# A change to a kernel

A Trainium2 kernel in Tile for eight cores. Each change is traced through the code before it is run; then its result is given, and at the end why.

## The inputs

From the reference program:

~~~python
D_MODEL = 1024
BATCH = 1
SEQ = 1024
DEPTH = 1
MEM_LEN = 256
DIFF_HEADS = 8
DIFF_HEAD_DIM = 64
DIFF_WIDTH = DIFF_HEADS * 2 * DIFF_HEAD_DIM
Q_BLOCK = 128
RET_HEADS = 4
RET_KEY_DIM = 128
RET_VAL_DIM = 256
RET_QK_WIDTH = RET_HEADS * RET_KEY_DIM
RET_WIDTH = RET_HEADS * RET_VAL_DIM
RET_CHUNK = 128
LRU_WIDTH = D_MODEL
LRU_BLOCKS = 8
LRU_BLOCK_W = LRU_WIDTH // LRU_BLOCKS
CONV_WIDTH = 4
LRU_C = 8.0
N_BRANCH = 3
XA_HEADS = 4
XA_HEAD_DIM = 128
XA_WIDTH = XA_HEADS * XA_HEAD_DIM
D_FF = 4 * D_MODEL
IN_WIDTHS = (DIFF_WIDTH, DIFF_WIDTH, DIFF_WIDTH, RET_QK_WIDTH, RET_QK_WIDTH, RET_WIDTH, RET_WIDTH, LRU_WIDTH, LRU_WIDTH, N_BRANCH * D_MODEL)
IN_COLS = 3 * DIFF_WIDTH + 2 * RET_QK_WIDTH + 2 * RET_WIDTH + 2 * LRU_WIDTH + N_BRANCH * D_MODEL
kernel_name = 'hybrid_diffattn_retention_rglru_gated'
~~~

The reference program's inputs, by name, type and shape, before any split over the cores:

~~~text
x: bfloat16 [1, 1024, 1024]
mem: bfloat16 [1, 256, 1024]
norm_mix: bfloat16 [1, 1024]
w_in: bfloat16 [1, 1024, 11264]
diff_lq1: bfloat16 [1, 64]
diff_lk1: bfloat16 [1, 64]
diff_lq2: bfloat16 [1, 64]
diff_lk2: bfloat16 [1, 64]
diff_subln: bfloat16 [1, 128]
lru_conv_w: bfloat16 [1, 4, 1, 1024]
lru_conv_b: bfloat16 [1, 1024]
lru_wa: bfloat16 [1, 8, 128, 128]
lru_ba: bfloat16 [1, 1024]
lru_wx: bfloat16 [1, 8, 128, 128]
lru_bx: bfloat16 [1, 1024]
lru_lambda: bfloat16 [1, 1024]
w_branch: bfloat16 [1, 3, 1024, 1024]
w_out: bfloat16 [1, 1024, 1024]
norm_xattn: bfloat16 [1, 1024]
norm_mem: bfloat16 [1, 1024]
xa_wq: bfloat16 [1, 1024, 512]
xa_wkv: bfloat16 [1, 1024, 1024]
xa_wo: bfloat16 [1, 512, 1024]
norm_mlp: bfloat16 [1, 1024]
mlp_w1: bfloat16 [1, 1024, 4096]
mlp_w2: bfloat16 [1, 4096, 1024]
norm_final: bfloat16 [1024]
~~~

## The kernel

This version passes the check below.

~~~python
from contextlib import ExitStack
import numpy as np
import concourse.bass as bass
import concourse.tile as tile
from concourse import mybir
from concourse.libnrt import PhysicalAddress, get_dma_mask_from_physical, logical_to_physical_core_id
from concourse.kernels.custom_comms.mesh import (
    tile_mesh_allgather_device,
    tile_mesh_alltoall_device,
)
BF = mybir.dt.bfloat16
HF = mybir.dt.float16
F32 = mybir.dt.float32
ACT = mybir.ActivationFunctionType
ALU = mybir.AluOpType
AX = mybir.AxisListType
ALL = ("core_a", "core_b", "hbm")
GROUPS = [list(range(8))]
S = 1024
D = 1024
KT = 8
P = 128
def input_shard_spec():
    return {
        "lru_conv_w": (None, None, None, ALL),
        "lru_conv_b": (None, ALL),
        "lru_wa": (None, ALL, None, None),
        "lru_wx": (None, ALL, None, None),
        "lru_ba": (None, ALL),
        "lru_bx": (None, ALL),
        "lru_lambda": (None, ALL),
        "xa_wkv": (None, None, ALL),
    }
def _tables():
    f = np.float32
    pos = np.arange(S, dtype=f)
    lin = np.linspace(0.0, 1.0, 64, dtype=f)
    angle = np.repeat((f(1.0) / np.power(f(10000.0), lin)).astype(f), 2)
    phase = (angle[:, None] * pos[None, :]).astype(f)
    cos, sin = np.cos(phase), np.sin(phase)
    rot = np.zeros((P, P), f)
    for i in range(64):
        rot[2 * i + 1, 2 * i] = -1.0
        rot[2 * i, 2 * i + 1] = 1.0
    ident = np.eye(P, dtype=f)
    r = np.arange(P)
    neg = np.where(r[None, :] > r[:, None], f(-30000.0), f(0.0)).astype(f)
    ia = np.zeros((P, 2, P), f)
    ma = np.zeros((P, 2, P), f)
    for h in range(2):
        for b in range(2):
            ia[b * 64:(b + 1) * 64, h, :] = ident[h * 64:(h + 1) * 64, :]
            ma[b * 64:(b + 1) * 64, h, :] = neg[h * 64:(h + 1) * 64, :]
    keep = (r[:, None] <= r[None, :]).astype(f)
    big = np.concatenate([cos, sin], axis=1)
    small = np.concatenate([ident, rot, ia.reshape(P, 256), ma.reshape(P, 256), keep], axis=1)
    logg = np.log(1.0 - np.exp2(-5.0 - np.arange(4, dtype=np.float64)))
    hv = np.zeros((8 * P, 8), f)
    for c in range(8):
        lg = logg[c // 2]
        m = np.arange(P)
        hv[c * P:(c + 1) * P, 0] = np.exp(-(m + 1) * lg) * 128.0 ** -0.5
        hv[c * P:(c + 1) * P, 1] = 4.0 * 1e-5 * np.exp(-2.0 * (m + 1) * lg)
        hv[c * P:(c + 1) * P, 2] = np.exp(128.0 * lg)
        hv[c * P:(c + 1) * P, 3] = np.exp((127 - m) * lg) * 128.0 ** -0.5
        hv[c * P:(c + 1) * P, 4:8] = (c % 2) * np.exp(128.0 * np.arange(4) * lg)
    return big.astype(np.float16), small.astype(np.float16), hv
def kernel(tc: tile.TileContext, ins: dict, outs: list) -> None:
    nc = tc.nc
    v, a, pe, gp, sp = nc.vector, nc.scalar, nc.tensor, nc.gpsimd, nc.sync
    out = outs[0]
    big_np, small_np, hv_np = _tables()
    big_t = nc.inline_tensor(big_np, name="tab_big")
    small_t = nc.inline_tensor(small_np, name="tab_small")
    hv_t = nc.inline_tensor(hv_np, name="tab_hv")
    pid = nc.partition_id()
    par = pid % 2
    x_in, w_in = ins["x"], ins["w_in"]
    with (
        tc.sbuf_pool(name="const", bufs=1) as cp,
        tc.sbuf_pool(name="keep", bufs=1) as kp,
        tc.sbuf_pool(name="wts", bufs=1) as wp,
        tc.psum_pool(name="ps", bufs=1) as pp,
    ):
        p1 = ExitStack()
        ap = p1.enter_context(tc.sbuf_pool(name="p1", bufs=1))
        tp = ap
        ep = p1.enter_context(tc.sbuf_pool(name="early", bufs=1))
        def bank(dt=F32, shape=(P, 512)):
            return pp.tile(list(shape), dt, tag="m", bufs=4, name="m")
        wblk = {}
        base = dict(dq=0, dk=1024, dv=2048, rq=3072, rk=3584, rv0=4096, rv1=4096 + P, rg0=5120, rg1=5120 + P, lx=6144, ly=7168, g0=8192, g1=9216, g2=10240)
        def load_block(n):
            wblk[n] = ep.tile([P, KT, P], BF, tag="wblk", bufs=7, name="wblk")
            if n in ("rq", "rk"):
                off = (pid // 2) * P + base[n]
            elif n[:2] in ("rv", "rg"):
                off = (pid // 2) * (2 * P) + base[n]
            else:
                off = pid * P + base[n]
            src = w_in[0, :, bass.ds(off, P)].rearrange("(k p) c -> p k c", p=P)
            sp.dma_start(out=wblk[n][:], in_=src)
        small = cp.tile([P, 896], HF, name="small")
        ident = small[:, 0:128]
        rotm = small[:, 128:256]
        ia = small[:, 256:512].rearrange("p (h c) -> p h c", h=2)
        ma = small[:, 512:768].rearrange("p (h c) -> p h c", h=2)
        keep = small[:, 768:896]
        big = cp.tile([P, 2, 512], HF, name="big")
        hv = cp.tile([P, 8], F32, name="hv")
        ex = cp.tile([P, 1], F32, name="ex")
        v.memset(ex[:], -0.5)
        def rsq(o, i):
            gp.tensor_tensor(o, i, ex[:].to_broadcast(list(i.shape)), ALU.pow)
        vmix = cp.tile([8, P], BF, name="vmix")
        NR = 33
        vec = cp.tile([NR, P], BF, name="vec")
        xts = []
        def load_x(t):
            xr = tp.tile([P, D], BF, tag="w2k", bufs=8, name="xt")
            sp.dma_start(out=xr[:], in_=x_in[0, t * P:(t + 1) * P, :])
            xts.append(xr)
        load_x(0)
        load_x(1)
        sp.dma_start(out=small[:, 0:128], in_=small_t[:, 0:128])
        sp.dma_start(out=vmix[:], in_=ins["norm_mix"][0, :].rearrange("(k p) -> k p", p=P))
        load_x(2)
        load_x(3)
        load_block("lx")
        load_x(4)
        load_x(5)
        load_block("dq")
        load_x(6)
        load_x(7)
        for i, n in enumerate(["norm_xattn", "norm_mem", "norm_mlp"]):
            sp.dma_start(out=vec[8 * i:8 * i + 8, :], in_=ins[n][0, :].rearrange("(k p) -> k p", p=P))
        sp.dma_start(out=vec[24:28, :], in_=ins["lru_conv_w"][0, :, 0, :])
        for i, n in enumerate(["lru_conv_b", "lru_ba", "lru_bx", "lru_lambda", "diff_subln"]):
            sp.dma_start(out=vec[28 + i:29 + i, :], in_=ins[n][0:1, :])
        load_block("dk")
        wax = ap.tile([P, 2, P], BF, name="wax")
        sp.dma_start(out=wax[:, 0], in_=ins["lru_wa"][0, 0, :, :])
        sp.dma_start(out=wax[:, 1], in_=ins["lru_wx"][0, 0, :, :])
        load_block("dv")
        sp.dma_start(out=small[:, 128:896], in_=small_t[:, 128:896])
        lam4 = cp.tile([P, 4, 64], BF, name="lam4")
        for i, n in enumerate(["diff_lq1", "diff_lk1", "diff_lq2", "diff_lk2"]):
            sp.dma_start(out=lam4[:, i, :], in_=ins[n][0, :].partition_broadcast(P))
        for n in ("rv0", "rv1", "ly", "rk", "rq", "rg0"):
            load_block(n)
        sp.dma_start(out=big[:], in_=big_t[:, :].rearrange("p (h s) -> p h s", h=2)[:, :, bass.ds(par * 512, 512)])
        sp.dma_start(out=hv[:], in_=hv_t[bass.ds(pid * P, P), :])
        load_block("rg1")
        memts = []
        for t in range(2):
            m = tp.tile([P, D], BF, tag="w2k", bufs=8, name=f"memt{t}")
            sp.dma_start(out=m[:], in_=ins["mem"][0, t * P:(t + 1) * P, :])
            memts.append(m)
        wkv = ep.tile([P, KT, P], BF, tag="wblk", bufs=7, name="wkv")
        sp.dma_start(out=wkv[:], in_=ins["xa_wkv"][0, :, :].rearrange("(k p) c -> p k c", p=P))
        for n in ("g2", "g1", "g0"):
            load_block(n)
        x_own = kp.tile([P, D], BF, name="x_own")
        sp.dma_start(out=x_own[:], in_=x_in[0, bass.ds(pid * P, P), :])
        late = []
        def chunk():
            if late:
                return late[0].pop(0) if late[0] else wp.tile([P, KT, 512], BF, tag="chunk", bufs=10, name="chunk")
            return wp.tile([P, KT, 512], BF, tag="chunk", bufs=10, name="chunk")
        def load_cols(w2d, c0):
            t = chunk()
            src = w2d[:, c0:c0 + 512].rearrange("(k p) c -> p k c", p=P)
            for k in range(KT):
                sp.dma_start(out=t[:, k], in_=src[:, k])
            return t
        def load_rows(w2d, r0):
            t = chunk()
            tv = t[:].rearrange("p k c -> p (k c)").rearrange("p (k c) -> p k c", k=4)
            src = w2d[r0:r0 + 512, :].rearrange("(k p) c -> p k c", p=P)
            for h in range(2):
                sp.dma_start(out=tv[:, 2 * h:2 * h + 2], in_=src[:, 2 * h:2 * h + 2])
            return tv
        br_w = {}
        for b in (2, 1, 0):
            for hf in range(2):
                br_w[b, hf] = load_cols(ins["w_branch"][0, b], 512 * hf)
        out_w = [load_cols(ins["w_out"][0], 512 * hf) for hf in range(2)]
        identb = cp.tile([P, P], BF, name="identb")
        v.tensor_copy(identb[:], ident)
        gmix = cp.tile([P, KT], F32, name="gmix")
        vp = bank(BF, (P, 48))
        pe.transpose(out=vp[:, 0:8], in_=vmix[:], identity=identb[0:8, 0:8])
        v.tensor_copy(gmix[:], vp[:, 0:8])
        def norm_diag(tiles, tag):
            n = len(tiles)
            ss = tp.tile([P, n], F32, tag="ss", bufs=3, name="ss")
            for j, src in enumerate(tiles):
                junk = tp.tile([P, D], HF, tag="xn", bufs=2, name="xn")
                if j % 2 == 0:
                    a.activation(junk[:], src[:], ACT.Square, accum_out=ss[:, j:j + 1])
                else:
                    v.scalar_tensor_tensor(junk[:], src[:], 1.0, src[:], ALU.mult, ALU.mult, accum_out=ss[:, j:j + 1])
            rs = tp.tile([P, n], F32, tag="rs", bufs=3, name="rs")
            gp.tensor_scalar(rs[:], ss[:], 1.0 / D, 1e-6, ALU.mult, ALU.add)
            rsq(rs[:], rs[:])
            return diag(rs) if tag == "x" else rs
        def diag(rs):
            n = rs.shape[1]
            dgs = tp.tile([P, n, P], HF, tag="w1k", bufs=4, name="dgs")
            for j in range(n):
                v.tensor_scalar(dgs[:, j], ident, rs[:, j:j + 1], None, ALU.mult)
            return dgs
        hT = ep.tile([P, KT, S], HF, name="hT")
        def x_half(hf, dgs):
            sl = slice(hf * 512, (hf + 1) * 512)
            for k in range(KT):
                ps = bank(F32, (P, 4, P))
                for j in range(4):
                    pe.matmul(ps[:, j], lhsT=xts[4 * hf + j][:, k * P:(k + 1) * P], rhs=dgs[:, j], start=True, stop=True)
                if k % 2 == 0:
                    a.activation(hT[:, k, sl], ps[:], ACT.Copy, scale=gmix[:, k:k + 1])
                else:
                    v.tensor_scalar(hT[:, k, sl], ps[:], gmix[:, k:k + 1], None, ALU.mult)
        def proj_fm(n, hf):
            ps = bank()
            for k in range(KT):
                pe.matmul(ps[:], lhsT=wblk[n][:, k], rhs=hT[:, k, hf * 512:(hf + 1) * 512], start=(k == 0), stop=(k == KT - 1))
            return ps
        def proj_rm(n, g4):
            ps = bank(F32, (P, 4, P))
            for j in range(4):
                t = g4 * 4 + j
                for k in range(KT):
                    pe.matmul(ps[:, j], lhsT=hT[:, k, t * P:(t + 1) * P], rhs=wblk[n][:, k], start=(k == 0), stop=(k == KT - 1))
            return ps
        acopy = lambda o, i: a.copy(o, i)
        vcopy = lambda o, i: v.tensor_copy(o, i)
        H = [slice(0, 512), slice(512, 1024)]
        oT0 = ap.tile([P, 8, P], HF, name="oT0")
        split8 = lambda t: t.rearrange("p (r c) -> p r c", r=8)
        rT = {b: kp.tile([P, 8, P], HF, name=f"rT{b}") for b in range(3)}
        flat = lambda t: t.rearrange("p a b -> p (a b)")
        vT = cp.tile([P, NR], F32, name="vT")
        g_mem = vT[:, 8:16]
        sc = cp.tile([P, 12], F32, name="sc")
        dcw = cp.tile([P, 4, P], HF, name="dcw")
        lp = cp.tile([P, 2, 64], F32, name="lp")
        lm = cp.tile([P, 8], F32, name="lm")
        nlam = lm[:, 5:6]
        sub8 = cp.tile([P, 1], F32, name="sub8")
        def small_vectors():
            vp = bank(BF, (P, 48))
            pe.transpose(out=vp[:, 0:NR], in_=vec[:, :], identity=identb[0:NR, 0:NR])
            v.tensor_copy(vT[:], vp[:, 0:NR])
            lamv = vT[:, 31:32]
            v.tensor_scalar(sc[:, 0:1], lamv, -1.0, None, ALU.mult)
            v.tensor_tensor(sc[:, 1:2], lamv, sc[:, 0:1], ALU.min)
            a.activation(sc[:, 2:3], sc[:, 1:2], ACT.Exp)
            a.activation(sc[:, 3:4], sc[:, 2:3], ACT.Ln, bias=1.0)
            v.tensor_scalar(sc[:, 4:5], sc[:, 0:1], 0.0, None, ALU.max)
            v.tensor_tensor(sc[:, 5:6], sc[:, 4:5], sc[:, 3:4], ALU.add)
            v.tensor_scalar(sc[:, 6:7], sc[:, 5:6], 4.0, None, ALU.mult)
            v.tensor_scalar(sc[:, 7:8], sc[:, 5:6], -4.0, None, ALU.mult)
            v.tensor_scalar(sc[:, 8:10], vT[:, 29:31], 0.5, None, ALU.mult)
            for j in range(4):
                v.tensor_scalar(dcw[:, j], ident, vT[:, 24 + j:25 + j], None, ALU.mult)
            v.tensor_scalar(sub8[:], vT[:, 32:33], 0.8 * 128.0 ** 0.5, None, ALU.mult)
            v.tensor_tensor(lp[:], lam4[:, 0::2, :], lam4[:, 1::2, :], ALU.mult)
            v.tensor_reduce(lm[:, 0:2], lp[:], AX.X, ALU.add)
            a.activation(lm[:, 2:4], lm[:, 0:2], ACT.Exp)
            v.tensor_tensor(lm[:, 4:5], lm[:, 3:4], lm[:, 2:3], ALU.subtract)
            v.tensor_scalar(lm[:, 5:6], lm[:, 4:5], -0.2, None, ALU.add)
        lxp = ap.tile([P, S + 4], HF, tag="lxp", name="lxp")
        v.memset(lxp[:, 0:4], 0.0)
        xc = ap.tile([P, S], HF, tag="xc", name="xc")
        tr = ap.tile([P, S], F32, name="tr")
        ti = ap.tile([P, S], HF, tag="ti", name="ti")
        aa = ap.tile([P, S], F32, name="aa")
        m2 = ap.tile([P, S], F32, tag="a5", name="m2")
        ixc = ap.tile([P, S], HF, tag="a4", name="ixc")
        hh = ap.tile([P, S], HF, name="hh")
        m3 = ap.tile([P, S], HF, tag="rgt", name="m3")
        def lru_in(hf):
            v.tensor_copy(lxp[:, 4 + hf * 512:4 + (hf + 1) * 512], proj_fm("lx", hf)[:])
        def lru_conv(hf):
            ps = bank()
            for j in range(4):
                pe.matmul(ps[:], lhsT=dcw[:, j], rhs=lxp[:, 1 + j + hf * 512:1 + j + (hf + 1) * 512], start=(j == 0), stop=(j == 3))
            a.activation(xc[:, H[hf]], ps[:], ACT.Identity, bias=vT[:, 28:29])
        def lru_gates():
            for gi in range(2):
                for hf in range(2):
                    ps = bank()
                    pe.matmul(ps[:], lhsT=wax[:, gi], rhs=xc[:, H[hf]], start=True, stop=True)
                    a.activation((tr, ti)[gi][:, H[hf]], ps[:], ACT.Tanh, bias=sc[:, 8 + gi:9 + gi], scale=0.5)
            a.activation(aa[:], tr[:], ACT.Exp, bias=sc[:, 7:8], scale=sc[:, 7:8])
            a.activation(tr[:], tr[:], ACT.Tanh, bias=sc[:, 6:7], scale=sc[:, 6:7])
            v.scalar_tensor_tensor(ixc[:], ti[:], 1.0, xc[:], ALU.add, ALU.mult)
            v.tensor_tensor(m2[:], aa[:], aa[:], ALU.mult)
            v.scalar_tensor_tensor(m2[:], m2[:], 1.0, tr[:], ALU.add, ALU.mult)
            a.activation(m3[:], m2[:], ACT.Sqrt, scale=0.25)
            v.tensor_tensor(ixc[:], m3[:], ixc[:], ALU.mult)
            v.tensor_tensor_scan(hh[:], aa[:], ixc[:], 0.0, ALU.mult, ALU.add)
        def lru_y():
            pss = [proj_fm("ly", hf) for hf in range(2)]
            gy = ap.tile([P, S], HF, tag="lxp", name="gy")
            for hf in range(2):
                a.activation(gy[:, H[hf]], pss[hf][:], ACT.Gelu_apprx_tanh)
            v.tensor_tensor(gy[:], hh[:], gy[:], ALU.mult)
            tile_mesh_alltoall_device(tc, rT[2][:], split8(gy[:]), replica_groups=GROUPS)
        dq = ap.tile([P, S], HF, name="dq")
        dk = ap.tile([P, S], HF, name="dk")
        dv = ap.tile([P, 8, P], HF, name="dv")
        s0 = ap.tile([P, 8], F32, name="s0")
        att = {}
        def att_q(hf):
            a.activation(dq[:, H[hf]], proj_fm("dq", hf)[:], ACT.Copy, scale=0.125)
        def att_k(hf):
            v.tensor_copy(dk[:, H[hf]], proj_fm("dk", hf)[:])
        def att_v(g4):
            a.copy(dv[:, g4 * 4:g4 * 4 + 4], proj_rm("dv", g4)[:])
        def att_s(i):
            n = (i + 1) * P
            if i < 4:
                one = pp.tile([P, 2, 512], F32, tag="s", bufs=2, name="s")
                sps = [one[:, 0], one[:, 1]]
            else:
                sps = [pp.tile([P, 1024], F32, tag="s", bufs=2, name="s")[:] for _ in range(2)]
            for b0 in range(0, n, 512):
                b1 = min(b0 + 512, n)
                for c in range(2):
                    r0 = slice(64 * c, 64 * c + 64)
                    pe.matmul(sps[c][:, b0:b1], lhsT=dq[r0, i * P:(i + 1) * P], rhs=dk[r0, b0:b1], start=True, stop=b1 < n)
            for h in range(2):
                for c in range(2):
                    r0 = slice(64 * c, 64 * c + 64)
                    pe.matmul(sps[c][:, n - P:n], lhsT=ia[r0, h], rhs=ma[r0, h], start=False, stop=(h == 1))
            nm = tp.tile([P, 2], F32, tag="nm", bufs=4, name="nm")
            if i < 4:
                v.tensor_reduce(nm[:], one[:, :, 0:n], AX.X, ALU.max, negate=True)
            pr, sums = [], []
            for c in range(2):
                if i >= 4:
                    v.tensor_reduce(nm[:, c:c + 1], sps[c][:, 0:n], AX.X, ALU.max, negate=True)
                pb = tp.tile([P, 1024], HF, tag="w2k", bufs=8, name="pb")
                sm = s0[:, i:i + 1] if c == 0 else tp.tile([P, 1], F32, tag="sm", bufs=2, name="sm")[:]
                a.activation(pb[:, 0:n], sps[c][:, 0:n], ACT.Exp, bias=nm[:, c:c + 1], accum_out=sm)
                pr.append(pb)
                sums.append(sm)
            att[i] = pr, sums
        def att_d(i):
            pr, sums = att[i]
            rc = tp.tile([P, 2], F32, tag="rc", bufs=2, name="rc")
            v.reciprocal(rc[:, 0:1], sums[1])
            v.tensor_scalar(rc[:, 1:2], sums[0], rc[:, 0:1], nlam, ALU.mult, ALU.mult)
            dg = tp.tile([P, P], HF, tag="dg", bufs=2, name="dg")
            v.tensor_scalar(dg[:], ident, rc[:, 1:2], None, ALU.mult)
            att[i] = pr, dg
        def att_t(i):
            pr, dg = att[i]
            aT = tp.tile([P, 8, P], HF, tag="xn", bufs=2, name="aT")
            for b0 in range(0, i + 1, 4):
                b1 = min(b0 + 4, i + 1)
                ps = bank(F32, (P, 4, P))
                for kb in range(b0, b1):
                    pe.matmul(ps[:, kb - b0], lhsT=pr[0][:, kb * P:(kb + 1) * P], rhs=ident, start=True, stop=False)
                    pe.matmul(ps[:, kb - b0], lhsT=pr[1][:, kb * P:(kb + 1) * P], rhs=dg[:], start=False, stop=True)
                (acopy if b0 else vcopy)(aT[:, b0:b1], ps[:, 0:b1 - b0])
            att[i] = aT
        def att_o(i):
            g4, j4 = divmod(i, 4)
            if j4 == 0:
                att["po"] = pp.tile([P, 4, P], F32, tag="m", bufs=4, name="po")
            po, aT = att["po"], att[i]
            for kb in range(i + 1):
                pe.matmul(po[:, j4], lhsT=aT[:, kb], rhs=dv[:, kb], start=(kb == 0), stop=(kb == i))
            if j4 < 3:
                return
            ob = tp.tile([P, 4, P], F32, tag="f2k", bufs=2, name="ob")
            a.copy(ob[:], po[:])
            att["ob", g4] = ob
        def att_m(g4):
            ob = att["ob", g4]
            sq = tp.tile([P, 4, P], F32, tag="f2k", bufs=2, name="sq")
            st = tp.tile([P, 12], F32, tag="st", bufs=2, name="st")
            v.tensor_tensor(sq[:], ob[:], ob[:], ALU.mult)
            v.tensor_reduce(st[:, 0:4], sq[:], AX.X, ALU.add)
            sl = s0[:, g4 * 4:g4 * 4 + 4]
            v.scalar_tensor_tensor(st[:, 4:8], sl, 128.0 * 1e-5, sl, ALU.mult, ALU.mult)
            v.tensor_tensor(st[:, 8:12], st[:, 0:4], st[:, 4:8], ALU.add)
            rsq(st[:, 8:12], st[:, 8:12])
            att["n", g4] = ob, st
        def att_n(g4):
            ob, st = att["n", g4]
            on = tp.tile([P, 4, P], HF, tag="w1k", bufs=4, name="on")
            for j in range(4):
                v.tensor_scalar(on[:, j], ob[:, j], st[:, 8 + j:9 + j], None, ALU.mult)
            att["on", g4] = on
        def att_f(g4):
            on = att["on", g4]
            pt = bank(HF, (P, 4, P))
            for j in range(4):
                pe.transpose(out=pt[:, j], in_=on[:, j], identity=ident)
            a.activation(oT0[:, g4 * 4:g4 * 4 + 4], pt[:], ACT.Copy, scale=sub8[:])
            if g4 == 1:
                tile_mesh_alltoall_device(tc, rT[0][:], oT0[:], replica_groups=GROUPS)
        rv = ap.tile([P, 4, 2 * P], HF, name="rv")
        bst = ap.tile([P, 4, 6], F32, name="bst")
        ret = {}
        own = lambda k: hT[:, k, bass.ds(par * 512, 512)]
        def proj_own(n):
            ps = bank()
            for k in range(KT):
                pe.matmul(ps[:], lhsT=wblk[n][:, k], rhs=own(k), start=(k == 0), stop=(k == KT - 1))
            return ps
        def ret_qk(i):
            if not ret:
                ret["qk"] = ap.tile([P, 4, 512], HF, tag="tr", name="qk")
            acopy(ret["qk"][:, i], proj_own(("rq", "rk")[i])[:])
        def ret_v(g):
            ps = bank(F32, (P, 2, 2 * P))
            for j in range(2):
                for b in range(2):
                    for k in range(KT):
                        pe.matmul(ps[:, j, b * P:(b + 1) * P], lhsT=hT[:, k, bass.ds(par * 512 + (2 * g + j) * P, P)], rhs=wblk[f"rv{b}"][:, k], start=(k == 0), stop=(k == KT - 1))
            a.copy(rv[:, 2 * g:2 * g + 2], ps[:])
        def ret_rot(i):
            qk = ret["qk"]
            ps = bank()
            pe.matmul(ps[:], lhsT=rotm, rhs=qk[:, i], start=True, stop=True)
            t1 = tp.tile([P, 512], HF, tag="w1k", bufs=4, name="rt1")
            v.tensor_tensor(t1[:], ps[:], big[:, 1], ALU.mult)
            gp.tensor_tensor(qk[:, 2 + i], qk[:, i], big[:, 0], ALU.mult)
            v.tensor_tensor(qk[:, 2 + i], qk[:, 2 + i], t1[:], ALU.add)
        def ret_kt():
            ret["kc"] = kc = ap.tile([P, 4, P], HF, tag="a4", name="kc")
            pt = bank(HF, (P, 4, P))
            for n in range(4):
                pe.transpose(out=pt[:, n], in_=ret["qk"][:, 3, n * P:(n + 1) * P], identity=ident)
            a.activation(kc[:], pt[:], ACT.Copy, scale=hv[:, 3:4])
            ret["u"] = ap.tile([P, 4, 2 * P], F32, tag="a5", name="u")
        def ret_kv(g):
            kc, u = ret["kc"], ret["u"]
            ps = bank(F32, (P, 2, 2 * P))
            for j in range(2):
                pe.matmul(ps[:, j], lhsT=kc[:, 2 * g + j], rhs=rv[:, 2 * g + j], start=True, stop=True)
            if g == 0:
                v.tensor_copy(u[:, 1], ps[:, 0])
                v.scalar_tensor_tensor(u[:, 2], u[:, 1], hv[:, 2:3], ps[:, 1], ALU.mult, ALU.add)
                return
            us = ap.tile([P, 2 * P], BF, name="us")
            v.scalar_tensor_tensor(u[:, 3], u[:, 2], hv[:, 2:3], ps[:, 0], ALU.mult, ALU.add)
            v.scalar_tensor_tensor(us[:], u[:, 3], hv[:, 2:3], ps[:, 1], ALU.mult, ALU.add)
            ret["ur"] = ur = ap.tile([P, 8, 2 * P], BF, tag="aa", name="ur")
            tile_mesh_allgather_device(tc, ur[:], us[:], "R p f -> S p R f", replica_groups=GROUPS)
        def ret_prev():
            u = ret["u"]
            ret["prev"] = prev = ap.tile([P, 4, 2 * P], BF, tag="xc", name="prev")
            first = ret["ur"][:, bass.ds((pid // 2) * 2, 1)].rearrange("p o f -> p (o f)")
            v.tensor_scalar(prev[:, 0], first, hv[:, 4:5], None, ALU.mult)
            for n in range(1, 4):
                v.scalar_tensor_tensor(prev[:, n], first, hv[:, 4 + n:5 + n], u[:, n], ALU.mult, ALU.add)
        def ret_g(b):
            if b == 0:
                ret["rgt"] = ap.tile([P, 2, 512], HF, tag="rgt", name="rgt")
                ret["sg"] = ap.tile([P, 4, 2, P], HF, tag="ti", name="sg")
            rgt, sg = ret["rgt"], ret["sg"]
            ps = proj_own(f"rg{b}")
            a.activation(rgt[:, b], ps[:], ACT.Tanh, scale=0.5)
            v.scalar_tensor_tensor(sg[:, :, b], rgt[:, b].rearrange("p (n c) -> p n c", n=4), 1.0, ps[:].rearrange("p (n c) -> p n c", n=4), ALU.add, ALU.mult)
        def ret_s():
            qk = ret["qk"]
            ps = bank(F32, (P, 4, P))
            sT = tp.tile([P, 4, P], BF, tag="w1k", bufs=4, name="sT")
            for j in range(4):
                c = slice(j * P, (j + 1) * P)
                pe.matmul(ps[:, j], lhsT=qk[:, 3, c], rhs=qk[:, 2, c], start=True, stop=True)
            v.scalar_tensor_tensor(sT[:], ps[:], hv[:, 0:1], keep.unsqueeze(1).to_broadcast([P, 4, P]), ALU.mult, ALU.mult)
            ret["sT"] = sT
        def ret_o(g):
            qk, sT, prev = ret["qk"], ret["sT"], ret["prev"]
            if g == 0:
                ret["o_r"] = ap.tile([P, 4, 2 * P], F32, tag="a5", name="o_r")
            o_r = ret["o_r"]
            po = bank(F32, (P, 2, 2 * P))
            for j in range(2):
                n = 2 * g + j
                pe.matmul(po[:, j], lhsT=sT[:, n], rhs=rv[:, n], start=True, stop=False)
                pe.matmul(po[:, j], lhsT=qk[:, 2, n * P:(n + 1) * P], rhs=prev[:, n], start=False, stop=True)
            a.copy(o_r[:, 2 * g:2 * g + 2], po[:])
        def ret_bst(g):
            for n in (2 * g, 2 * g + 1):
                v.bn_stats(bst[:, n], ret["o_r"][:, n])
        def ret_n(step):
            o_r = ret["o_r"]
            if step == 0:
                ret["mv"] = mv = ap.tile([P, 4, 2], F32, name="mv")
                for n in range(4):
                    v.bn_aggr(mv[:, n], bst[:, n])
                ret["rr"] = rr = ap.tile([P, 4], F32, name="rr")
                v.tensor_scalar(rr[:], mv[:, :, 1], 4.0, hv[:, 1:2], ALU.mult, ALU.add)
                rsq(rr[:], rr[:])
                ret["sgo"] = sgo = ap.tile([P, 8, 2, P], HF, tag="aa", name="sgo")
                gp.memset(sgo[:, bass.ds(4 - par * 4, 4)], 0.0)
                return
            mv, rr = ret["mv"], ret["rr"]
            ret["o_n"] = o_n = ap.tile([P, 4, 2, P], HF, tag="rgt", name="o_n")
            for n in range(4):
                v.tensor_scalar(o_n[:, n].rearrange("p b c -> p (b c)"), o_r[:, n], mv[:, n, 0:1], rr[:, n:n + 1], ALU.subtract, ALU.mult)
        def ret_f():
            pt = bank(HF, (P, 4, 2, P))
            for n in range(4):
                for b in range(2):
                    pe.transpose(out=pt[:, n, b], in_=ret["o_n"][:, n, b], identity=ident)
            sg, sgo = ret["sg"], ret["sgo"]
            v.tensor_tensor(sgo[:, bass.ds(par * 4, 4)], pt[:], sg[:], ALU.mult)
            ret["rT"] = ap.tile([P, 4, 2, 2 * P], HF, tag="rTw", name="rTw")
            tile_mesh_alltoall_device(tc, ret["rT"][:].rearrange("p a b f -> p (a b) f"), sgo[:].rearrange("p r b c -> p r (b c)"), replica_groups=GROUPS)
        def ret_rT():
            v.tensor_copy(rT[1][:].rearrange("p (a b) c -> p a (b c)", a=4).unsqueeze(2), ret["rT"][:, :, bass.ds(pid // 4, 1)])
        mgs = kp.tile([P, KT, P], HF, name="mgs")
        tg = {b: kp.tile([P, 8, P], HF, name=f"tg{b}") for b in range(3)}
        gsd = {}
        def gate(b, hf):
            if hf == 0:
                gsd[b] = tp.tile([P, S], HF, tag="w2k", bufs=8, name="gs")
            gs = gsd[b][:, H[hf]]
            a.activation(gs, proj_fm(f"g{b}", hf)[:], ACT.Tanh, scale=0.5)
            v.tensor_scalar(gs, gs, 0.5, 0.5, ALU.mult, ALU.add)
            if hf == 1:
                tile_mesh_alltoall_device(tc, tg[b][:], gsd[b][:].rearrange("p (r c) -> p r c", r=8), replica_groups=GROUPS)
        def branch(b, h):
            w = 2 if (b, h) == (0, 1) else 4
            for m0 in range(0, 4, w):
                ps = bank(F32, (P, w, P))
                for m in range(w):
                    for k in range(KT):
                        pe.matmul(ps[:, m], lhsT=br_w[b, h][:, k, (m0 + m) * P:(m0 + m + 1) * P], rhs=rT[b][:, k], start=(k == 0), stop=(k == KT - 1))
                sl = slice(4 * h + m0, 4 * h + m0 + w)
                if b == 2:
                    v.tensor_tensor(mgs[:, sl], tg[b][:, sl], ps[:], ALU.mult)
                else:
                    t = kp.tile([P, w, P], HF, tag="mgt", bufs=2, name="mgt")
                    v.tensor_tensor(t[:], tg[b][:, sl], ps[:], ALU.mult)
                    v.tensor_tensor(mgs[:, sl], mgs[:, sl], t[:], ALU.add)
        kva = kp.tile([P, 8, 256], HF, name="kva")
        mm = {}
        def mem_norm():
            mm["r"] = norm_diag(memts, "m")
            mm["h"] = [tp.tile([P, 4, 2 * P], HF, tag="w2k", bufs=8, name="hmT") for _ in range(2)]
        def mem_diag():
            mm["d"] = diag(mm["r"])
        def mem_t(q):
            for k2 in (2 * q,):
                ps = bank(F32, (P, 2, 2, P))
                for kk in range(2):
                    for t in range(2):
                        pe.matmul(ps[:, kk, t], lhsT=memts[t][:, (k2 + kk) * P:(k2 + kk + 1) * P], rhs=mm["d"][:, t], start=True, stop=True)
                for kk in range(2):
                    dst, g = mm["h"][(k2 + kk) // 4][:, (k2 + kk) % 4], g_mem[:, k2 + kk:k2 + kk + 1]
                    if kk and q < 2:
                        v.tensor_scalar(dst, ps[:, kk].rearrange("p a b -> p (a b)"), g, None, ALU.mult)
                    else:
                        a.activation(dst, ps[:, kk], ACT.Copy, scale=g)
        def mem_kv():
            hmTs = mm["h"]
            kvp = ap.tile([P, 256], HF, name="kvp")
            ps = bank()
            for k in range(KT):
                pe.matmul(ps[:, 0:256], lhsT=wkv[:, k], rhs=hmTs[k // 4][:, k % 4], start=(k == 0), stop=(k == KT - 1))
            for t in range(2):
                for k in range(KT):
                    pe.matmul(ps[:, 256 + t * P:256 + (t + 1) * P], lhsT=hmTs[k // 4][:, k % 4, t * P:(t + 1) * P], rhs=wkv[:, k], start=(k == 0), stop=(k == KT - 1))
            v.tensor_copy(kvp[:], ps[:, bass.ds((pid // 4) * 256, 256)])
            tile_mesh_allgather_device(tc, kva[:], kvp[:], "R p f -> S p R f", replica_groups=GROUPS)
        with tc.manual_schedule(engines={mybir.EngineType.PE, mybir.EngineType.Pool}):
            d0 = norm_diag(xts[0:4], "x")
            x_half(0, d0)
            d1 = norm_diag(xts[4:8], "x")
            lru_in(0)
            att_q(0)
            att_k(0)
            x_half(1, d1)
            lru_in(1)
            small_vectors()
            att_q(1)
            lru_conv(0)
            lru_conv(1)
            att_k(1)
            lru_gates()
            att_s(0)
            att_v(0)
            att_s(1)
            att_d(0)
            att_v(1)
            ret_v(0)
            att_t(0)
            att_d(1)
            ret_v(1)
            att_o(0)
            lru_y()
            att_t(1)
            att_s(2)
            ret_qk(1)
            att_o(1)
            ret_qk(0)
            mem_norm()
            att_d(2)
            att_t(2)
        with tc.manual_schedule(engines={mybir.EngineType.PE, mybir.EngineType.Pool, mybir.EngineType.DVE, mybir.EngineType.Activation}):
            att_s(3)
            ret_rot(1)
            mem_diag()
            att_d(3)
            ret_g(0)
            att_o(2)
            mem_t(0)
            ret_g(1)
            mem_t(1)
            att_t(3)
            att_s(4)
            att_d(4)
            gate(2, 0)
            gate(2, 1)
            att_o(3)
            ret_kt()
            att_t(4)
            att_s(5)
            ret_kv(0)
            att_d(5)
            ret_kv(1)
            gate(1, 0)
            ret_rot(0)
            att_o(4)
            att_t(5)
            att_s(6)
            att_m(0)
            mem_t(2)
            mem_t(3)
            ret_s()
            att_d(6)
            mem_kv()
            att_o(5)
            ret_prev()
            gate(1, 1)
            ret_o(0)
            ret_o(1)
            att_t(6)
            att_s(7)
            ret_bst(0)
            ret_bst(1)
            ret_n(0)
            att_n(0)
            att_d(7)
            gate(0, 0)
            att_o(6)
            att_f(0)
            gate(0, 1)
            att_t(7)
            ret_n(1)
            att_o(7)
            ret_f()
            att_m(1)
            branch(2, 0)
            att_n(1)
            ret_rT()
            branch(2, 1)
            att_f(1)
            branch(1, 0)
            branch(1, 1)
            branch(0, 0)
            branch(0, 1)
        p1.close()
        p2 = ExitStack()
        ap = tp = p2.enter_context(tc.sbuf_pool(name="p2", bufs=1, reuse_waits="tile"))
        lp2 = p2.enter_context(tc.sbuf_pool(name="late", bufs=1, reuse_waits="tile"))
        late.append([lp2.tile([P, KT, 512], BF, name=f"late{i}") for i in range(5)])
        wq_w = load_cols(ins["xa_wq"][0], 0)
        wo_w = load_rows(ins["xa_wo"][0], 0)
        w1_w = [load_cols(ins["mlp_w1"][0], 512 * j) for j in range(8)]
        w2_w = {}
        for hf in range(2):
            for q in range(4):
                w2_w[hf, q] = load_cols(ins["mlp_w2"][0, q * 1024:(q + 1) * 1024, :], 512 * hf)
        gfin = ap.tile([P, D], BF, name="gfin")
        sp.dma_start(out=gfin[:], in_=ins["norm_final"][:].partition_broadcast(P))
        ones = ap.tile([P, 1], BF, name="ones")
        v.memset(ones[:], 1.0)
        def fm(acc, w, rhs, ks, ms, start, stop):
            for m in ms:
                for k in ks:
                    pe.matmul(acc[:, m], lhsT=w(k, m), rhs=rhs[:, k], start=start and k == ks[0] and m == ms[0], stop=stop and k == ks[-1] and m == ms[-1])
        LO, HI = range(4), range(4, 8)
        col = lambda t: (lambda k, m: t[:, k, (m % 4) * P:(m % 4 + 1) * P])
        def gain_evac(dst, src, half, g):
            m = half * 4
            v.tensor_tensor(dst[:, m:m + 2], src[:, 0:2], g[:, m:m + 2].unsqueeze(2).to_broadcast([P, 2, P]), ALU.mult)
            for i in (2, 3):
                a.activation(dst[:, m + i], src[:, i], ACT.Copy, scale=g[:, m + i:m + i + 1])
        def sumsq(xT, nm, c=1.0):
            sq = ap.tile([P, KT, P], BF, tag="sqb", bufs=1, name="sqb")
            for h in range(2):
                a.activation(sq[:, 4 * h:4 * h + 4], xT[h][:], ACT.Square)
            ps = bank()
            ms = ap.tile([P, 1], F32, name=nm)
            def fin():
                for k in range(KT):
                    pe.matmul(ps[:, 0:1], lhsT=sq[:, k], rhs=ones[:], start=(k == 0), stop=(k == KT - 1))
                v.tensor_scalar(ms[:], ps[:, 0:1], c / D, 1e-6 * c, ALU.mult, ALU.add)
                return ms
            return fin
        with tc.manual_schedule(engines={mybir.EngineType.PE, mybir.EngineType.Pool}):
            xT = [pp.tile([P, 4, P], F32, tag="s", bufs=2, name="xT") for _ in range(2)]
            for m in range(KT):
                pe.matmul(xT[m // 4][:, m % 4], lhsT=x_own[:, m * P:(m + 1) * P], rhs=identb[:], start=(m % 4 == 0), stop=False)
            for h in range(2):
                fm(xT[h], col(out_w[h]), mgs, LO, LO, False, False)
            hx = ap.tile([P, KT, P], HF, name="hx")
            for h in range(2):
                fm(xT[h], col(out_w[h]), mgs, HI, LO, False, True)
                gain_evac(hx, xT[h], h, vT[:, 0:8])
            ss1 = sumsq(xT, "ss1", 128.0)
            qp = [bank(F32, (P, 2, P)) for _ in range(2)]
            for g in range(2):
                fm(qp[g], lambda k, m: wq_w[:, k, (2 * g + m) * P:(2 * g + m + 1) * P], hx, LO, range(2), True, False)
            qx = ap.tile([P, 4, P], HF, name="qx")
            for g in range(2):
                fm(qp[g], lambda k, m: wq_w[:, k, (2 * g + m) * P:(2 * g + m + 1) * P], hx, HI, range(2), False, True)
                if g == 0:
                    r1 = ap.tile([P, 1], F32, name="r1")
                    rsq(r1[:], ss1()[:])
                (acopy, vcopy)[g](qx[:, 2 * g:2 * g + 2], qp[g][:])
            x1T = ap.tile([P, KT, P], HF, name="x1T")
            for h in range(2):
                v.tensor_copy(x1T[:, 4 * h:4 * h + 4], xT[h][:])
            sx = [bank(F32, (P, 2, 256)) for _ in range(2)]
            for h in range(4):
                pe.matmul(sx[h // 2][:, h % 2], lhsT=qx[:, h], rhs=kva[:, h, 0:256], start=True, stop=True)
            nmx = ap.tile([P, 4], F32, name="nmx")
            bx = ap.tile([P, 4], F32, name="bx")
            px = ap.tile([P, 4, 256], HF, name="px")
            smx = ap.tile([P, 4], F32, name="smx")
            rsx = ap.tile([P, 4], F32, name="rsx")
            dgx = ap.tile([P, 4, P], HF, name="dgx")
            pxT = ap.tile([P, 8, P], HF, name="pxT")
            ox = ap.tile([P, 4, P], HF, name="ox")
            for h in range(4):
                sh = sx[h // 2][:, h % 2]
                if h % 2 == 0:
                    v.tensor_reduce(nmx[:, h:h + 2], sx[h // 2][:], AX.X, ALU.max, negate=True)
                    v.tensor_scalar(bx[:, h:h + 2], nmx[:, h:h + 2], r1[:], None, ALU.mult)
                a.activation(px[:, h], sh, ACT.Exp, bias=bx[:, h:h + 1], scale=r1[:], accum_out=smx[:, h:h + 1])
                v.reciprocal(rsx[:, h:h + 1], smx[:, h:h + 1])
                v.tensor_scalar(dgx[:, h], ident, rsx[:, h:h + 1], None, ALU.mult)
            xT = [pp.tile([P, 4, P], F32, tag="s", bufs=2, name="xT") for _ in range(2)]
            for m in range(KT):
                pe.matmul(xT[m // 4][:, m % 4], lhsT=ident, rhs=x1T[:, m], start=(m % 4 == 0), stop=False)
            for g in range(2):
                pt = bank(F32, (P, 4, P))
                for h in (2 * g, 2 * g + 1):
                    for t in range(2):
                        pe.matmul(pt[:, (h % 2) * 2 + t], lhsT=px[:, h, t * P:(t + 1) * P], rhs=dgx[:, h], start=True, stop=True)
                a.copy(pxT[:, 4 * g:4 * g + 2], pt[:, 0:2])
                v.tensor_copy(pxT[:, 4 * g + 2:4 * g + 4], pt[:, 2:4])
            for g in range(2):
                po = bank(F32, (P, 2, P))
                for h in range(2):
                    for t in range(2):
                        pe.matmul(po[:, h], lhsT=kva[:, 4 + 2 * g + h, t * P:(t + 1) * P], rhs=pxT[:, (2 * g + h) * 2 + t], start=(t == 0), stop=(t == 1))
                (acopy, vcopy)[g](ox[:, 2 * g:2 * g + 2], po[:])
            hf_ = ap.tile([P, KT, P], HF, name="hf_")
            wo_col = lambda h: (lambda k, m: wo_w[:, k, (4 * h + m) * P:(4 * h + m + 1) * P])
            for h in range(2):
                fm(xT[h], wo_col(h), ox, range(2), LO, False, False)
            for h in range(2):
                fm(xT[h], wo_col(h), ox, range(2, 4), LO, False, True)
                gain_evac(hf_, xT[h], h, vT[:, 16:24])
            x2T = ap.tile([P, KT, P], HF, name="x2T")
            for h in range(2):
                v.tensor_copy(x2T[:, 4 * h:4 * h + 4], xT[h][:])
            ss2 = sumsq(xT, "ss2")
            r2 = ap.tile([P, 1], F32, name="r2")
            x2 = ap.tile([P, D], F32, name="x2")
            aTm = ap.tile([P, 32, P], BF, name="aTm")
            for j in range(8):
                ps = bank(F32, (P, 4, P))
                fm(ps, col(w1_w[j]), hf_, LO, LO, True, False)
                fm(ps, col(w1_w[j]), hf_, HI, LO, False, True)
                rl = tp.tile([P, 4, P], BF, tag="rl", bufs=2, name="rl")
                a.activation(rl[:], ps[:], ACT.Relu)
                v.tensor_tensor(aTm[:, 4 * j:4 * j + 4], rl[:], rl[:], ALU.mult)
                if j == 2:
                    v.reciprocal(r2[:], ss2()[:])
                if j == 3:
                    pt = bank(HF, (P, KT, P))
                    for k in range(KT):
                        pe.transpose(out=pt[:, k], in_=x2T[:, k], identity=ident)
                    v.tensor_copy(x2[:], flat(pt[:]))
            x3 = ap.tile([P, D], F32, name="x3")
            pieces = [(0, 512), (512, 768), (768, 1024)]
            ss3 = ap.tile([P, 3], F32, name="ss3")
            for i, (c0, c1) in enumerate(pieces):
                acc = bank(F32, (P, c1 - c0))
                for kk in range(32):
                    pe.matmul(acc[:], lhsT=aTm[:, kk], rhs=w2_w[c0 // 512, kk // 8][:, kk % 8, c0 % 512:c0 % 512 + c1 - c0], start=(kk == 0), stop=(kk == 31))
                v.scalar_tensor_tensor(x3[:, c0:c1], acc[:], r2[:], x2[:, c0:c1], ALU.mult, ALU.add)
                junk = ap.tile([P, 512], BF, tag="junk", bufs=1, name="junk")
                a.activation(junk[:, 0:c1 - c0], x3[:, c0:c1], ACT.Square, accum_out=ss3[:, i:i + 1])
                v.tensor_tensor(x3[:, c0:c1], x3[:, c0:c1], gfin[:, c0:c1], ALU.mult)
        r3 = ap.tile([P, 2], F32, name="r3")
        v.tensor_tensor(r3[:, 0:1], ss3[:, 0:1], ss3[:, 1:2], ALU.add)
        v.tensor_scalar(r3[:, 0:1], r3[:, 0:1], 1.0 / D, 1e-6, ALU.mult, ALU.add)
        gp.tensor_scalar(r3[:, 1:2], ss3[:, 2:3], 1.0 / D, r3[:, 0:1], ALU.mult, ALU.add)
        rsq(r3[:, 1:2], r3[:, 1:2])
        NP = 4
        W = D // NP
        y = [ap.tile([P, W], BF, name=f"y{i}") for i in range(NP)]
        for i in range(NP):
            c = slice(i * W, (i + 1) * W)
            if i % 2 == 0:
                v.tensor_scalar(y[i][:], x3[:, c], r3[:, 1:2], None, ALU.mult)
            else:
                a.activation(y[i][:], x3[:, c], ACT.Copy, scale=r3[:, 1:2])
        ya = [ap.tile([P, 8, W], BF, name=f"ya{i}") for i in range(NP)]
        with tc.collective(replica_groups=GROUPS, shared_outs=[t[:] for t in ya], sems=NP) as cc:
            for arm in tc.SwitchCoreId([mybir.EngineType.Pool, mybir.EngineType.SP], n=256):
                rank = arm.logical % 8
                phys = lambda r: logical_to_physical_core_id(arm.logical - rank + r, arm.node_id_4, trn_type="TRN2")
                mask = lambda r: get_dma_mask_from_physical(phys(r), phys(0))
                dst = PhysicalAddress.from_phys(phys(0), node_id=arm.node_id_4)
                for i in range(NP):
                    cc.remote_dma(ya[i][:, rank], y[i][:], remote_sem=cc.sems[i], pid=dst.pnc, routing_id=dst.rid, dma_engine_mask=mask(rank))
                if rank == 0:
                    for i in range(NP):
                        cc.wait_inc(cc.sems[i], sum(mask(r).bit_count() for r in range(8)), acquire=[ya[i][:]])
                        sp.dma_start(out=out[0, :, i * W:(i + 1) * W].rearrange("(r p) d -> p r d", p=P), in_=ya[i][:])
        p2.close()
~~~

## The check

Each version is built for the chip and then run in the instruction-level simulator with its race detector on. The run must end, and the outputs must be finite and agree with the reference within bounds. A version can fail by a data race, a semaphore race, a deadlock, NaN or inf, wrong values, a read of memory that it has not written, or a refusal by the build. The simulator fills memory that was never written with NaN and refuses most reads of bytes that still belong to an earlier tile. Tile gives a tile its slot at its first write; tiles of one tag take their slots in the order in which the code first writes them, while other ready work may be reordered; a deadlock over slots is found when the kernel is built.

## Change 1, to the kernel above

~~~diff
--- before.py
+++ after.py
@@ -381,10 +381,13 @@
             att["ob", g4] = ob
         def att_m(g4):
             ob = att["ob", g4]
+            st = tp.tile([P, 12], F32, tag="st", bufs=2, name="st")
             sq = tp.tile([P, 4, P], F32, tag="f2k", bufs=2, name="sq")
-            st = tp.tile([P, 12], F32, tag="st", bufs=2, name="st")
-            v.tensor_tensor(sq[:], ob[:], ob[:], ALU.mult)
-            v.tensor_reduce(st[:, 0:4], sq[:], AX.X, ALU.add)
+            for j in range(4):
+                if g4 == 0 or j % 2:
+                    a.activation(sq[:, j], ob[:, j], ACT.Square, accum_out=st[:, j:j + 1])
+                else:
+                    v.scalar_tensor_tensor(sq[:, j], ob[:, j], 1.0, ob[:, j], ALU.mult, ALU.mult, accum_out=st[:, j:j + 1])
             sl = s0[:, g4 * 4:g4 * 4 + 4]
             v.scalar_tensor_tensor(st[:, 4:8], sl, 128.0 * 1e-5, sl, ALU.mult, ALU.mult)
             v.tensor_tensor(st[:, 8:12], st[:, 0:4], st[:, 4:8], ALU.add)
@@ -621,6 +624,7 @@
             att_s(4)
             att_d(4)
             gate(2, 0)
+            ret_rot(0)
             gate(2, 1)
             att_o(3)
             ret_kt()
@@ -630,38 +634,37 @@
             att_d(5)
             ret_kv(1)
             gate(1, 0)
-            ret_rot(0)
             att_o(4)
+            mem_t(2)
+            mem_t(3)
             att_t(5)
             att_s(6)
+            ret_prev()
+            att_d(6)
+            ret_s()
             att_m(0)
-            mem_t(2)
-            mem_t(3)
-            ret_s()
-            att_d(6)
+            att_o(5)
+            gate(1, 1)
             mem_kv()
-            att_o(5)
-            ret_prev()
-            gate(1, 1)
+            att_t(6)
             ret_o(0)
             ret_o(1)
-            att_t(6)
             att_s(7)
             ret_bst(0)
             ret_bst(1)
+            att_d(7)
             ret_n(0)
-            att_n(0)
-            att_d(7)
             gate(0, 0)
             att_o(6)
-            att_f(0)
             gate(0, 1)
             att_t(7)
             ret_n(1)
             att_o(7)
             ret_f()
             att_m(1)
+            att_n(0)
             branch(2, 0)
+            att_f(0)
             att_n(1)
             ret_rT()
             branch(2, 1)
~~~

### Trace

1. Hunks in order.
   - `att_m`: `st` (tag "st", 2 bufs) is named before `sq` (tag "f2k", 2 bufs). Square and sum go per j, on ScalarE (`g4 == 0` or odd j) or VectorE, with `accum_out` into `st[:, j:j+1]`.
   - `ret_rot(0)` moves up between `gate(2, 0)` and `gate(2, 1)`: tag "w1k", `qk[:, 2]`, one "m" bank.
   - `mem_t(2)`, `mem_t(3)`, `ret_prev`, `ret_s`, `att_m(0)`, `mem_kv`, `gate(1, 1)`, `att_t(6)` and `att_d(7)` change places.
   - `att_n(0)` moves from before `att_d(7)` to after `att_m(1)`, and `att_f(0)` to after `branch(2, 0)`.

2. New operands in `att_m`. `sq[:, j]` and `ob[:, j]` are [P, 128] F32 in SBUF, and `accum_out` is a [P, 1] F32 column. `norm_diag` uses both forms. Columns 0..3 of `st` are all written for either g4: four on ScalarE for g4=0; 0 and 2 on VectorE with 1 and 3 on ScalarE for g4=1. The later `v.tensor_tensor(st[:, 8:12], st[:, 0:4], ...)` therefore reads written bytes, and Tile supplies the waits across engines.

3. Does `ret_rot(0)` read `qk[:, 0]` too early? `ret_qk(0)` wrote it in the previous block, and `big` and `rotm` are loaded at the start. `ret_s`, the first reader of `qk[:, 2]`, still follows. "w1k" then holds the memory `dgs` until `mem_t(3)`, plus a short-lived `rt1`: within 4.

4. Tag "w2k" (8) at the earlier `mem_t(2)`, which first writes the second `hmT`. Live tiles: two `memt`, the first `hmT`, `gs` of gate 1, two `pb` of i=5, and possibly `gs` of gate 2 while its exchange runs. That is 7, and the new one makes 8. `mem_t(3)` and `att_t(5)` then release four before `att_s(6)` takes two. No cycle here.

5. `ret_prev` before `att_m(0)`: `ur` was requested in `ret_kv(1)`, so VectorE waits on an exchange already issued, whose `us` it wrote earlier. `prev` (tag "xc") follows the last `xc` reader. `o_r` (tag "a5") comes after `ret_prev`, the last reader of `u`. `mem_kv` still follows `mem_t(3)`.

6. Tag "f2k", 2 slots. Its only tiles, in first-write order, are ob0 (`a.copy(ob[:], po[:])` in `att_o(3)`), sq0 (`att_m(0)`), ob1 (`att_o(7)`) and sq1 (`att_m(1)`). Who last reads ob0? `att_n(0)`: `v.tensor_scalar(on[:, j], ob[:, j], st[:, 8 + j:9 + j], ...)`. In the earlier order that stood before `att_o(7)`, so ob0 and sq0 were both free when ob1 and sq1 came.

7. The new order is `att_o(7)`, `ret_f()`, `att_m(1)`, `att_n(0)`. At `att_o(7)` ob0 is live and sq0 is dead after `att_m(0)`, so ob1 can take the second slot. At `att_m(1)` sq1 needs a slot: one holds ob0, unread by `att_n(0)`, and the other holds ob1, which `att_m(1)` itself and `att_n(1)` read. Neither is free. sq1 must wait for `att_n(0)`.

8. Can `att_n(0)` run first? It is on VectorE, and the block is `tc.manual_schedule(engines={... DVE, Activation})`, so VectorE keeps the written order. For g4=1, j=0 takes the `else` arm: the first write of sq1 is `v.scalar_tensor_tensor(sq[:, j], ...)` on VectorE, ahead of `att_n(0)` on that queue. The Trainium skill states that the VectorE queue is strict FIFO, so the later instruction cannot pass the waiting one.

9. Would strict rotation of slots escape it? ob1 would then need ob0's slot. The ScalarE copy in `att_o(7)` waits for `att_n(0)`, which stands behind `att_m(1)` on VectorE, which reads ob1. This is a cycle too.

10. Remaining places: "st" holds st0 and st1, exactly 2, both live until their `att_n`. `att_f(0)` still follows `att_n(0)` and precedes `att_f(1)`, whose exchange reads all of `oT0`.

11. Weighing: the four "f2k" tiles now overlap three deep (ob0, ob1, sq1) in two slots, and the releasing read stands behind the allocating write on one ordered engine. This holds on every schedule the block permits, and the builder should find the cycle before any data moves. The forecast is a deadlock over slots.

Verdict before the run: it deadlocks (chance of passing: 4 in 100).

### Result

The version deadlocked.

~~~text
concourse.bass_interp.DeadlockException: Deadlock detected!
Tile sq_1353 (needed by I-1355, InstActivation from kernel.py::388) is waiting for a slot of tag 'f2k' of pool 'p1' (bufs=2); all of that tag's slots are held by ob_1333, ob_979.
Tile chunk_1681 (needed by I-1682, InstDMACopy from kernel.py::174) is waiting for a slot of tag 'chunk' (without tag= or offset=, a tile's tag is its name) of pool 'wts' (bufs=10); all of that tag's slots are held by chunk_1654, chunk_1663, chunk_1672, chunk_209, chunk_218, chunk_227, chunk_236, chunk_245, chunk_254, chunk_263.
If the tiles on a line above must be live at the same time, raise bufs= for their tag or give some of them another tag.
Core 0, ins I-1356, InstTensorScalarPtr from kernel.py::390 deadlocked waiting for instruction I-1354, InstTensorScalarPtr from kernel.py::390 to start in instruction I-1356
Core 0, ins I-1357, InstActivation from kernel.py::388 deadlocked waiting for instruction I-1355, InstActivation from kernel.py::388 to start in instruction I-1357
Core 0, ins I-1358, InstTensorScalarPtr from kernel.py::392 deadlocked waiting for instruction I-1356, InstTensorScalarPtr from kernel.py::390 to start in instruction I-1358
Core 0, ins I-1359, InstTensorTensor from kernel.py::393 deadlocked waiting for instruction I-1354, InstTensorScalarPtr from kernel.py::390 to complete in instruction I-1359
Core 0, ins I-1359, InstTensorTensor from kernel.py::393 deadlocked waiting for instruction I-1356, InstTensorScalarPtr from kernel.py::390 to complete in instruction I-1359
Core 0, ins I-1359, InstTensorTensor from kernel.py::393 deadlocked waiting for instruction I-1358, InstTensorScalarPtr from kernel.py::392 to complete in instruction I-1359
Core 0, ins I-1359, InstTensorTensor from kernel.py::393 deadlocked waiting for instruction I-1355, InstActivation from kernel.py::388 to complete in instruction I-1359
[cut]
~~~

## Trying a fix

Steps 7 and 8 found it: sq_1353 is sq1, and ob_979 and ob_1333 are ob0 and ob1, filling both 'f2k' slots. A repair must put ob0's last read, `att_n(0)`, before sq1's first write; one swap does so and keeps the deferral past `ret_f()`.

~~~diff
--- before.py
+++ after.py
@@ -662,6 +662,6 @@
             att_o(7)
             ret_f()
+            att_n(0)
             att_m(1)
-            att_n(0)
             branch(2, 0)
             att_f(0)
~~~

ob1 takes the slot that sq0 left, `att_n(0)` then frees ob0's slot, and sq1 takes it, so 'f2k' never needs three. `att_n(0)` waits only for finished statistics and a free 'w1k' slot, of which at most two are then in use. No memory is added. The main risk is a second fault in the other moved calls, hidden so far; 'w2k' peaks at exactly 8 and its releases precede the next requests. Chance of passing: 88 in 100.

The patched version passed the check.

The pass confirms that the swap removes the "f2k" cycle and that the other moved calls hid no second fault from this check; the patched version was not run on a chip. For the check the patch cures the fault. The reorder was not the only possible repair, as "must" above says: the message itself names a larger `bufs=`, which would take more memory, or another tag. It gives up one step of the deferral: `att_n(0)` again precedes `att_m(1)`, while still following `ret_f()`. The per-j sums, the other moves and the late `att_f(0)` stay; no hunk was tested alone.

## Why change 1 failed

The rule: a tile takes its slot at its first write, as the check states, and gives it up only after every access to it, which is how Tile releases tiles. A first write into a full tag therefore deadlocks if every access that could release a slot waits for that write, through data or through the order of an engine that `tc.manual_schedule` fixes. Here `att_n(0)` stands behind the writes of sq1 on VectorE. Before change 1, `att_n(0)` stood before `att_d(7)`, so ob0 was already released when `att_m(1)` asked for its tile.

On a chip. The build stops while the instructions are being ordered, so no program exists and nothing reaches a chip.

The trace in hindsight. Steps 6 to 8 decided it. The message shows step 7's allocation, with two `ob` tiles holding the slots, so step 9's strict rotation did not arise.

The message names the Activation I-1355 as needing the tile, while step 8 names the VectorE write. Both write that tile, and I-1354 on VectorE is reported unstarted too.

The patched version keeps the moves of `ret_rot(0)`, `mem_t(2)`, `ret_prev` and the rest, and its pass settles the doubts of steps 3 to 5 and 10 in the simulator. Step 2's `accum_out` forms stand there unchanged, with `sq` in F32.

To carry over. When a change moves the last reader of a tile past a later allocation of the same tag, recount the live tiles of that tag at each first write and compare with `bufs`. If the tag is full, check whether the releasing read stands behind the waiting write on an engine whose order is fixed, or depends on that write through other instructions.
